# A change to a kernel

A Trainium2 kernel in raw Bass. Each change is traced through the code before it is run; then its result is given, and at the end why.

## The inputs

From the reference program:

~~~python
D_MODEL = 1024
BATCH = 1
SEQ = 2048
DEPTH = 2
CHUNK = 64
D_MIX = D_MODEL
N_GROUPS = 4
GROUP_W = D_MIX // N_GROUPS
HEAD_DIM = 64
N_HEADS_G = GROUP_W // HEAD_DIM
FOX_BLOCK = 128
SWA_WINDOW = 128
SWA_CHUNKS = SWA_WINDOW // CHUNK
SWA_KV_HEADS = 2
KV_W = SWA_KV_HEADS * HEAD_DIM
RWKV_LORA = 64
RWKV_PRE = 3 * GROUP_W + 2 * RWKV_LORA
CONV_WIDTH = 3
ROPE_THETA = 10000.0
EPS = 1e-6
RWKV_LN_EPS = 64e-5
IN_COLS = (GROUP_W, GROUP_W, GROUP_W, N_HEADS_G, GROUP_W,
           RWKV_PRE, GROUP_W,
           GROUP_W, KV_W, KV_W, GROUP_W,
           GROUP_W, GROUP_W, GROUP_W, GROUP_W)
D_IN = 3 * GROUP_W + N_HEADS_G + GROUP_W + RWKV_PRE + GROUP_W + GROUP_W + 2 * KV_W + GROUP_W + 4 * GROUP_W
kernel_name = "hybrid_fox_rwkv7_swa_shortconv_trunk"
_drawn_inputs = setup_inputs
def setup_inputs(seed: int = 0) -> dict:
    key = jax.random.key(seed)
    ks = jax.random.split(key, 24)
    f32 = jnp.float32
    L = DEPTH
    def nrm(k, shape, scale):
        return jax.random.normal(k, shape, f32) * scale
    return {
        "x": nrm(ks[0], (BATCH, SEQ, D_MODEL), 1.0),
        "norm_g": 1.0 + nrm(ks[1], (L, D_MODEL), 0.02),
        "w_in": nrm(ks[2], (L, D_MODEL, D_IN), D_MODEL ** -0.5),
        "fox_b_f": 2.0 + nrm(ks[3], (L, N_HEADS_G), 0.5),
        "fox_q_norm": 1.0 + nrm(ks[4], (L, HEAD_DIM), 0.02),
        "fox_k_norm": 1.0 + nrm(ks[5], (L, HEAD_DIM), 0.02),
        "rwkv_mu": jax.random.uniform(ks[6], (L, RWKV_PRE), f32),
        "rwkv_w0": -3.0 + nrm(ks[7], (L, GROUP_W), 0.5),
        "rwkv_w_up": nrm(ks[8], (L, RWKV_LORA, GROUP_W), 0.1 * RWKV_LORA ** -0.5),
        "rwkv_a0": nrm(ks[9], (L, GROUP_W), 0.1),
        "rwkv_a_up": nrm(ks[10], (L, RWKV_LORA, GROUP_W), 0.5 * RWKV_LORA ** -0.5),
        "rwkv_k_k": 0.85 + nrm(ks[11], (L, GROUP_W), 0.05),
        "rwkv_k_a": 1.0 + nrm(ks[12], (L, GROUP_W), 0.05),
        "rwkv_r_k": nrm(ks[13], (L, N_HEADS_G, HEAD_DIM), 0.1),
        "rwkv_ln_g": 1.0 + nrm(ks[14], (L, GROUP_W), 0.02),
        "rwkv_ln_b": nrm(ks[15], (L, GROUP_W), 0.02),
        "swa_sinks": nrm(ks[16], (L, N_HEADS_G), 0.5),
        "swa_q_norm": 1.0 + nrm(ks[17], (L, HEAD_DIM), 0.02),
        "swa_k_norm": 1.0 + nrm(ks[18], (L, HEAD_DIM), 0.02),
        "conv_w": nrm(ks[19], (L, CONV_WIDTH, GROUP_W), CONV_WIDTH ** -0.5),
        "w_out": nrm(ks[20], (L, D_MIX, D_MODEL), D_MIX ** -0.5),
    }
def setup_inputs(seed=0):
    import zlib
    import numpy as np
    out = dict(_drawn_inputs(seed))
    spreads = {}
    factors = {'fox_q_norm': 8.0,
     'fox_k_norm': 8.0,
     'rwkv_w_up': 8.0,
     'rwkv_a0': 3.029,
     'rwkv_k_k': 4.39,
     'rwkv_ln_g': 7.222,
     'rwkv_ln_b': 6.724,
     'swa_sinks': 8.0,
     'swa_q_norm': 8.0,
     'swa_k_norm': 8.0}
    for name, (base, spread) in spreads.items():
        noise = np.random.default_rng([zlib.crc32(name.encode()), seed]).standard_normal(out[name].shape)
        drawn = base * np.exp(spread * noise) if base else spread * noise
        out[name] = __import__('jax').numpy.asarray(drawn.astype(out[name].dtype))
    for name, factor in factors.items():
        out[name] = (out[name] * factor).astype(out[name].dtype)
    return out
~~~

## The kernel

This version passes the check below. Parts that the changes do not touch are left out, as marked.

~~~python
import concourse.bass as bass
from concourse import mybir
from contextlib import ExitStack
import numpy as np
F32 = mybir.dt.float32
F32R = mybir.dt.float32r
BF16 = mybir.dt.bfloat16
ALU = mybir.AluOpType
ACT = mybir.ActivationFunctionType
AX = mybir.AxisListType
L, T, DM = 2, 2048, 1024
GW, HD, NH = 256, 64, 4
DIN = 3972
KC = DM // 128
TB = 512
NB = T // TB
NT = T // 128
PAD = 64
CH = 64
R_FQ, R_FK, R_FV, R_FF, R_FG = 0, 256, 512, 768, 772
R_PRE, R_RG, R_SQ, R_SK, R_SV, R_SG = 1028, 1924, 2180, 2436, 2564, 2692
# ... lines 22 to 26 left out
def take(eng, sem, n):
    eng.wait_ge(sem, n)
    eng.sem_inc(sem, -n)
class Phase:
# ... lines 31 to 37 left out
    def sb(self, n, shape, dt=F32):
        return self.ctx.enter_context(self.nc.sbuf_tensor(f"{self.name}_{n}", shape, dt))
    def ps(self, n, shape, dt=F32):
        return self.ctx.enter_context(self.nc.psum_tensor(f"{self.name}_{n}", shape, dt))
    def sem(self, n):
        self.sems.append(self.nc.alloc_semaphore(f"{self.name}_{n}"))
        return self.sems[-1]
# ... lines 45 to 47 left out
def phase_load_x(nc, x, xT, consts, projT):
    with ExitStack() as ctx:
        P = Phase(nc, ctx, "lx")
        ident = P.sb("ident", [128, 128])
        xin, xo = P.sb("xin", [128, DM]), P.sb("xo", [128, KC, 128])
        zero = P.sb("zero", [128, PAD])
        pt = P.ps("pt", [128, KC, 128])
        c_in, x_in, t_done, o_rdy, st, z_rdy, z_st = (P.sem(n) for n in ("c_in", "x_in", "t_done", "o_rdy", "st", "z_rdy", "z_st"))
# ... lines 56 to 83 left out
def phase_store_x(nc, xT, out, consts):
    with ExitStack() as ctx:
        P = Phase(nc, ctx, "sx")
        ident = P.sb("ident", [128, 128])
        xin, xo = P.sb("xin", [128, KC, 128]), P.sb("xo", [128, DM])
        pt = P.ps("pt", [128, KC, 128])
        c_in, x_in, t_done, o_rdy, st = (P.sem(n) for n in ("c_in", "x_in", "t_done", "o_rdy", "st"))
# ... lines 91 to 112 left out
def phase_project(nc, l, xT, w_in, par, consts, projT):
    with ExitStack() as ctx:
        P = Phase(nc, ctx, "pj")
# ... lines 116 to 127 left out
        c_in, c_rdy, sq_rdy, ss_rdy, ss_free, var_rdy, sd_rdy, h_rdy, hi_rdy, sq_free, h_all = (
            P.sem(n) for n in ("c_in", "c_rdy", "sq_rdy", "ss_rdy", "ss_free", "var_rdy", "sd_rdy", "h_rdy", "hi_rdy", "sq_free", "h_all"))
# ... lines 130 to 142 left out
        def pairs(eng, body):
# ... lines 144 to 147 left out
            last = R_FG + (DIN - R_FG) // 256 * 256
# ... lines 149 to 151 left out
        def _(sp):
# ... lines 153 to 158 left out
            def body(r0, r1, m1):
                for q, r, m in ((0, r0, 128), (1, r1, m1)):
                    take(sp, raw_free[q], 1)
                    sp.dma_start(raw[q][:, :, 0:m], wl[:, bass.ds(r, m)].rearrange("(k p) c -> p k c", p=128)).then_inc(raw_in[q], 16)
                for q, r, m in ((0, r0, 128), (1, r1, m1)):
                    for b in range(NB):
                        take(sp, stage_rdy[b % 2], 1)
                        sp.dma_start(projT[bass.ds(r, m), PAD + b * TB:PAD + (b + 1) * TB], stage[b % 2][0:m, :]).then_inc(stage_st[b % 2], 16)
# ... lines 167 to 170 left out
        def _(act):
# ... lines 172 to 180 left out
            def body(r0, r1, m1):
                for q, m in ((0, 128), (1, m1)):
                    take(act, raw_in[q], 16)
                    take(act, w_free[q], 1)
                    nc.scalar.activation(w_hi[q][:, :, 0:m], raw[q][:, :, 0:m], ACT.Copy).then_inc(whi_rdy[q], 1)
            pairs(act, body)
        @block.gpsimd
        def _(pool):
# ... lines 189 to 198 left out
            def body(r0, r1, m1):
                for q, m in ((0, 128), (1, m1)):
                    take(pool, whi_rdy[q], 1)
                    ins = nc.gpsimd.tensor_tensor(w_lo[q][:, :, 0:m], raw[q][:, :, 0:m], w_hi[q][:, :, 0:m].bitcast(F32), ALU.subtract)
                    ins.then_inc(w_rdy[q], 1)
                    pool.drain().then_inc(raw_free[q], 1)
            pairs(pool, body)
        @block.tensor
        def _(pe):
# ... lines 208 to 219 left out
            def body(r0, r1, m1):
                for q, m in ((0, 128), (1, m1)):
                    take(pe, w_rdy[q], 1)
                    for b in range(NB):
                        take(pe, acc_free[b % 2], 1)
                        for k in range(KC):
                            cols = slice(b * TB, (b + 1) * TB)
                            nc.tensor.matmul(acc[b % 2][0:m, :], w_hi[q][:, k, 0:m], h_hi[:, k, cols], start=(k == 0), stop=False)
                            nc.tensor.matmul(acc[b % 2][0:m, :], w_hi[q][:, k, 0:m], h_lo[:, k, cols], start=False, stop=False)
                            ins = nc.tensor.matmul(acc[b % 2][0:m, :], w_lo[q][:, k, 0:m], h_hi[:, k, cols], start=False, stop=(k == KC - 1))
                        ins.then_inc(acc_rdy[b % 2], 1)
                    pe.drain().then_inc(w_free[q], 1)
            pairs(pe, body)
        @block.vector
        def _(v):
            v.wait_ge(c_in, 32)
            v.sem_inc(ss_free, 1)
            v.sem_inc(acc_free[0], 1)
            v.sem_inc(acc_free[1], 1)
            with v.Fori(0, NB // 2) as i:
                for q in range(2):
                    take(v, ss_rdy, 1)
                    nc.vector.tensor_scalar(rst[:], ss[:], 1.0 / DM, EPS, ALU.mult, ALU.add).then_inc(var_rdy, 1)
                    take(v, sd_rdy, 1)
                    nc.vector.reciprocal(rst[:], rst[:]).then_inc(ss_free, 1)
# ... lines 245 to 249 left out
            def body(r0, r1, m1):
                for q, m in ((0, 128), (1, m1)):
                    for b in range(NB):
                        take(v, acc_rdy[b % 2], 1)
                        take(v, stage_st[b % 2], 16)
                        nc.vector.tensor_copy(stage[b % 2][0:m, :], acc[b % 2][0:m, :]).then_inc(stage_rdy[b % 2], 1)
                        v.drain().then_inc(acc_free[b % 2], 1)
            v.sem_inc(stage_st[0], 16)
            v.sem_inc(stage_st[1], 16)
            pairs(v, body)
def phase_rwkv_prep(nc, l, projT, par, lora, consts, rw, pend):
    with ExitStack() as ctx:
        P = Phase(nc, ctx, "rp")
# ... lines 263 to 270 left out
        pw, pa, pk, pb = (P.ps(n, [128, 2, TB]) for n in ("pw", "pa", "pk", "pb"))
        c_in, p_in, xs_rdy, th_rdy, lora_rdy, t_rdy, cum_rdy, exp_rdy, sqk_rdy, ssk_rdy, sdk_rdy, rk_rdy, bs_rdy, out_rdy, st, pre_free, pst = (
            P.sem(n) for n in ("c_in", "p_in", "xs_rdy", "th_rdy", "lora_rdy", "t_rdy", "cum_rdy", "exp_rdy", "sqk_rdy", "ssk_rdy", "sdk_rdy", "rk_rdy", "bs_rdy", "out_rdy", "st", "pre_free", "pst"))
        half_rdy = P.sem("half_rdy")
        block = ctx.enter_context(nc.Block())
        @block.sync
        def _(sp):
# ... lines 278 to 281 left out
            with sp.Fori(0, NB) as i:
                take(sp, pre_free, 1)
                sp.dma_start(pre[:], projT[R_PRE:R_PRE + 896, bass.ds(i * TB + (PAD - 1), TB + 1)].rearrange("(k p) t -> p k t", p=128)).then_inc(p_in, 16)
                take(sp, out_rdy, 1)
                for n, buf in enumerate((b["ta"], b["tr"], b["tb"], b["tk"], xs[:, 4:6, :], b["bv"])):
                    sp.dma_start(rw[n * GW:(n + 1) * GW, bass.ds(i * TB, TB)].rearrange("(k p) t -> p k t", p=128), buf[:, :, :]).then_inc(st, 16)
                sp.wait_ge(st, 96)
                sp.sem_inc(st, -96)
                sp.sem_inc(pre_free, 1)
# ... lines 291 to 293 left out
        def _(v):
            v.wait_ge(c_in, 64)
            nc.vector.tensor_scalar(half[:], pars[:], 0.5, None, ALU.mult).then_inc(half_rdy, 1)
            v.sem_inc(pre_free, 1)
            V = nc.vector
            r_, k_, v_ = xs[:, 0:2, :], xs[:, 2:4, :], xs[:, 4:6, :]
            with v.Fori(0, NB) as i:
# ... lines 301 to 319 left out
                V.tensor_tensor(b["cmp"][:], b["cum"][:], b["lw"][:], ALU.subtract).then_inc(cum_rdy, 1)
# ... lines 321 to 347 left out
        def _(act):
            act.wait_ge(half_rdy, 1)
            A = nc.scalar.activation
            with act.Fori(0, NB) as i:
                take(act, xs_rdy, 1)
                A(th[:], xs[0:64, 6, :], ACT.Tanh).then_inc(th_rdy, 1)
# ... lines 354 to 358 left out
                ins.then_inc(t_rdy, 1)
# ... lines 360 to 362 left out
                A(b["pq"][:], b["cmp"][:], ACT.Exp).then_inc(exp_rdy, 1)
                take(act, ssk_rdy, 1)
                A(b["nrm"][:], pk[:], ACT.Sqrt).then_inc(sdk_rdy, 1)
        @block.tensor
        def _(pe):
            pe.wait_ge(c_in, 64)
            M = nc.tensor.matmul
# ... lines 370 to 384 left out
def phase_rwkv_scan(nc, l, rw, pend, consts, masks, mixT):
    with ExitStack() as ctx:
        P = Phase(nc, ctx, "rs")
        ident = P.sb("ident", [128, 128])
# ... lines 389 to 401 left out
        S = P.sb("S", [64, 2, NH, 64])
        yst = P.sb("yst", [64, NH, 128])
        bk = P.ps("bk", [128, 8, 512])
        def bank(i, w=128):
# ... lines 406 to 408 left out
        sems = ("c_in", "i_in", "tok", "n_rdy", "mb", "mk", "tok_ev", "d_rdy", "x1_rdy", "ak_rdy", "p2_m", "p2t_m", "p2_a", "p2_d", "s3a", "s3d", "p4_a", "x2_d", "s4a", "s4d", "p8_a", "x3_d",
                "s5", "x4", "s6a", "s6d", "x4_a", "y_d", "s7", "x5", "s8a", "s8d", "x5_a", "y2_d", "s9", "x6", "q_m", "q_a", "wz_m", "wz_d", "g_m", "g_d", "s_m", "s_d", "s2_m", "s2_d", "y_m", "y_a", "y_st", "in_free", "i_ok", "p4t_d", "y_ev")
        s = {n: P.sem(n) for n in sems}
# ... lines 412 to 414 left out
        def _(sp):
            sp.dma_start(ident[:], consts[:, 0:128]).then_inc(s["c_in"], 16)
            sp.dma_start(mk[:], masks.rearrange("p (k t) -> p k t", t=128)[:, 0:6, :]).then_inc(s["c_in"], 16)
            sp.dma_start(pe_all[:], pend.rearrange("(h c) n -> c h n", c=64)).then_inc(s["c_in"], 16)
            with sp.Fori(0, NT) as t:
# ... lines 420 to 427 left out
                sp.dma_start(mixT[GW:2 * GW, cols].rearrange("(h c) t -> c h t", c=64), yst[:]).then_inc(s["y_st"], 16)
            sp.wait_ge(s["y_st"], 16)
        @block.tensor
        def _(pe):
            pe.wait_ge(s["c_in"], 48)
            pe.wait_ge(s["i_ok"], 1)
            M, Tr = nc.tensor.matmul, nc.tensor.transpose
# ... lines 435 to 538 left out
        def _(v):
# ... lines 540 to 545 left out
            v.sem_inc(s["in_free"], 1)
# ... lines 547 to 549 left out
            with v.Fori(0, NT) as t:
# ... lines 551 to 555 left out
                V.tensor_tensor(Dt[:], two34[:, :, 0, :], mask(3), ALU.mult).then_inc(s["d_rdy"], 1)
# ... lines 557 to 567 left out
                V.tensor_tensor(x1[:], two34[:, :, 1, :], px[:, :, 1, :], ALU.add).then_inc(s["x2_d"], 1)
# ... lines 569 to 586 left out
                v.sem_inc(s["in_free"], 1)
# ... lines 588 to 593 left out
        def _(act):
            act.wait_ge(s["i_ok"], 2)
            act.sem_inc(s["y_st"], 16)
            act.sem_inc(s["y_ev"], 1)
            C = nc.scalar.copy
            def tk(n, c=1):
                take(act, s[n], c)
            with act.Fori(0, NT) as t:
# ... lines 602 to 625 left out
def phase_head_norm(nc, l, projT, par, consts, rope, fa):
    with ExitStack() as ctx:
        P = Phase(nc, ctx, "hn")
        pars, gsc = P.sb("pars", [128, NPAR]), P.sb("gsc", [128, 7])
        bones, perm = P.sb("bones", [128, 128]), P.sb("perm", [128, 128])
        cs = P.sb("cs", [128, 2, T])
        x, sq, rs, sw = (P.sb(n, [128, T]) for n in ("x", "sq", "rs", "sw"))
        f, g, one, F4 = P.sb("f", [4, T]), P.sb("g", [4, T]), P.sb("one", [4, T]), P.sb("F4", [4, 4, T])
        ss, pr = P.ps("ss", [128, T]), P.ps("pr", [128, T])
        names = ("c_in", "f_in", "z_rdy", "e_rdy", "F_rdy", "F_st", "x_in", "sq_rdy", "ss_rdy", "v_rdy", "r_rdy", "y_rdy", "sw_rdy", "o_rdy", "st", "x_free")
        s = {n: P.sem(n) for n in names}
        block = ctx.enter_context(nc.Block())
        def tiles(eng, body):
            with eng.Fori(0, 4) as i:
                body(i * 128, i, False)
            with eng.Fori(0, 3) as i:
                body(i * 128 + R_SQ, i + 4, True)
        @block.sync
        def _(sp):
# ... lines 645 to 648 left out
            sp.dma_start(f[:], projT[R_FF:R_FF + 4, PAD:PAD + T]).then_inc(s["f_in"], 16)
            def body(row, j, rot):
                take(sp, s["x_free"], 1)
                sp.dma_start(x[:], projT[bass.ds(row, 128), PAD:PAD + T]).then_inc(s["x_in"], 16)
                take(sp, s["o_rdy"], 1)
                sp.dma_start(projT[bass.ds(row, 128), PAD:PAD + T], x[:]).then_inc(s["st"], 16)
                take(sp, s["st"], 16)
                sp.sem_inc(s["x_free"], 1)
            tiles(sp, body)
# ... lines 658 to 661 left out
        def _(act):
            A = nc.scalar.activation
            take(act, s["z_rdy"], 1)
            A(g[:], g[:], ACT.Exp, scale=-1.0)
            act.drain()
            A(g[:], g[:], ACT.Ln, bias=1.0).then_inc(s["e_rdy"], 1)
            def body(row, j, rot):
                take(act, s["x_in"], 16)
                A(sq[:], x[:], ACT.Square).then_inc(s["sq_rdy"], 1)
                take(act, s["v_rdy"], 1)
                A(rs[:], rs[:], ACT.Ln)
                act.drain()
                A(rs[:], rs[:], ACT.Exp, scale=-0.5).then_inc(s["r_rdy"], 1)
            tiles(act, body)
        @block.tensor
        def _(pe):
            pe.wait_ge(s["c_in"], 64)
            def body(row, j, rot):
                take(pe, s["sq_rdy"], 1)
                for c in range(NB):
                    ins = nc.tensor.matmul(ss[:, c * TB:(c + 1) * TB], bones[:], sq[:, c * TB:(c + 1) * TB], start=True, stop=True)
                ins.then_inc(s["ss_rdy"], 1)
                if rot:
                    take(pe, s["y_rdy"], 1)
                    for c in range(NB):
                        ins = nc.tensor.matmul(pr[:, c * TB:(c + 1) * TB], perm[:], x[:, c * TB:(c + 1) * TB], start=True, stop=True)
                    ins.then_inc(s["sw_rdy"], 1)
            tiles(pe, body)
        @block.vector
        def _(v):
            V = nc.vector
            v.wait_ge(s["c_in"], 64)
            v.sem_inc(s["x_free"], 1)
            V.tensor_copy(gsc[:], pars[:, C_GN:C_GN + 7])
            v.drain()
            for c in (0, 4):
                V.tensor_scalar(gsc[:, c:c + 2], gsc[:, c:c + 2], HD ** -0.5, None, ALU.mult)
            take(v, s["f_in"], 16)
            V.tensor_scalar(f[:], f[:], pars[0:4, C_BF:C_BF + 1], None, ALU.add)
# ... lines 701 to 705 left out
            V.scalar_tensor_tensor(f[:], f[:], 0.0, g[:], ALU.min, ALU.subtract)
            v.drain()
            V.tensor_tensor_scan(F4[:, 0, :], one[:], f[:], 0.0, ALU.mult, ALU.add)
            v.drain()
            V.tensor_scalar(F4[:, 3, :], F4[:, 0, :], -1.0, None, ALU.mult).then_inc(s["F_rdy"], 1)
            def body(row, j, rot):
                take(v, s["ss_rdy"], 1)
                V.tensor_scalar(rs[:], ss[:], 1.0 / HD, EPS, ALU.mult, ALU.add).then_inc(s["v_rdy"], 1)
                take(v, s["r_rdy"], 1)
                ins = V.scalar_tensor_tensor(x[:], x[:], gsc[:, bass.ds(j, 1)], rs[:], ALU.mult, ALU.mult)
                if not rot:
                    ins.then_inc(s["o_rdy"], 1)
                    return
                v.drain().then_inc(s["y_rdy"], 1)
                take(v, s["sw_rdy"], 1)
                V.tensor_tensor(sw[:], pr[:], cs[:, 1, :], ALU.mult)
                V.tensor_tensor(x[:], x[:], cs[:, 0, :], ALU.mult)
                v.drain()
                V.tensor_tensor(x[:], x[:], sw[:], ALU.add).then_inc(s["o_rdy"], 1)
            tiles(v, body)
def phase_fox(nc, l, projT, fa, consts, mixT):
    with ExitStack() as ctx:
        P = Phase(nc, ctx, "fx")
        ident, cm = P.sb("ident", [128, 128]), P.sb("cm", [128, 128])
# ... lines 730 to 747 stand in the diff
            sp.dma_start(cm[:], consts[:, 1024:1152]).then_inc(s["c_in"], 16)
            with sp.Fori(0, NH) as h:
                take(sp, s["in_free"], 1)
                tok = slice(PAD, PAD + T)
                sp.dma_start(vc[:], projT[bass.ds(h * HD + R_FV, HD), tok]).then_inc(s["in"], 16)
                sp.dma_start(qs[0:64, :], projT[bass.ds(h * HD, HD), tok]).then_inc(s["in"], 16)
                sp.dma_start(ks[0:64, :], projT[bass.ds(h * HD + R_FK, HD), tok]).then_inc(s["in"], 16)
                sp.dma_start(qs[64:66, :], fa[bass.ds(h * 4, 2), :]).then_inc(s["in"], 16)
                sp.dma_start(ks[64:66, :], fa[bass.ds(h * 4 + 2, 2), :]).then_inc(s["in"], 16)
# ... lines 757 to 807 stand in the diff
            V = nc.vector
            v.wait_ge(s["c_in"], 32)
            V.tensor_copy(identb[:], ident[:])
# ... lines 811 to 854 stand in the diff
    with ExitStack() as ctx:
        P = Phase(nc, ctx, "sw")
        KW = 192
# ... lines 858 to 968 stand in the diff
        pars, bones = P.sb("pars", [128, NPAR]), P.sb("bones", [128, 128])
        wo_hi, wo_lo = P.sb("wo_hi", [128, KC, DM], F32R), P.sb("wo_lo", [128, KC, DM], F32R)
        raw = P.sb("raw", [128, DM])
        y, g, th = (P.sb(n, [128, KC, TB]) for n in ("y", "g", "th"))
        cv = P.sb("cv", [128, 3, 2, TB + 2])
        bv, sq = P.sb("bv", [128, 2, TB]), P.sb("sq", [128, 2, TB])
        m_hi, m_lo = P.sb("m_hi", [128, KC, TB], F32R), P.sb("m_lo", [128, KC, TB], F32R)
        stage = [P.sb(f"stage{q}", [128, TB]) for q in range(2)]
        pm, pv = P.ps("pm", [128, 2, TB]), P.ps("pv", [128, 2, TB])
        acc = [P.ps(f"acc{q}", [128, TB]) for q in range(2)]
        names = ("c_in", "raw_in", "raw_free", "rhi", "w_all", "y_in", "y_free", "g_in", "cv_in", "th_rdy", "u_rdy", "pm_rdy", "sq_rdy", "pv_rdy", "v_rdy", "r_rdy", "mix_rdy", "hi_rdy", "lo_rdy", "m_free", "x_st", "x_free", "x_in", "st_all", "y_in2")
        s = {n: P.sem(n) for n in names}
        acc_rdy = [P.sem(f"acc_rdy{q}") for q in range(2)]
        acc_free = [P.sem(f"acc_free{q}") for q in range(2)]
        stage_in = [P.sem(f"stage_in{q}") for q in range(2)]
        stage_rdy = [P.sem(f"stage_rdy{q}") for q in range(2)]
        stage_st = [P.sem(f"stage_st{q}") for q in range(2)]
        block = ctx.enter_context(nc.Block())
        wl = lay(w_out, l)
        @block.sync
        def _(sp):
            sp.dma_start(pars[:], lay(par, l)).then_inc(s["c_in"], 16)
            sp.dma_start(bones[:], consts[:, 256:384]).then_inc(s["c_in"], 16)
            def load_block(i):
                cols, pcols = bass.ds(i * TB, TB), bass.ds(i * TB + PAD, TB)
                take(sp, s["y_free"], 1)
                sp.dma_start(y[:, 0:6, :], mixT[0:768, cols].rearrange("(k p) t -> p k t", p=128)).then_inc(s["y_in"], 16)
                sp.dma_start(bv[:], rw[5 * GW:6 * GW, cols].rearrange("(k p) t -> p k t", p=128)).then_inc(s["y_in"], 16)
                for n, r in enumerate((R_CB, R_CC, R_CX)):
                    sp.dma_start(cv[:, n], projT[r:r + GW, bass.ds(i * TB + (PAD - 2), TB + 2)].rearrange("(k p) t -> p k t", p=128)).then_inc(s["y_in"], 16)
                for n, r in enumerate((R_FG, R_RG, R_SG, R_CG)):
                    sp.dma_start(g[:, 2 * n:2 * n + 2, :], projT[r:r + GW, pcols].rearrange("(k p) t -> p k t", p=128)).then_inc(s["g_in"], 16)
            with sp.Fori(0, KC) as k:
                take(sp, s["raw_free"], 1)
                sp.dma_start(raw[:], wl[bass.ds(k * 128, 128), :]).then_inc(s["raw_in"], 16)
            with sp.Fori(0, NB) as i:
                load_block(i)
                cols = bass.ds(i * TB, TB)
# ... lines 1007 to 1020 left out
        def _(act):
            A = nc.scalar.activation
            with act.Fori(0, KC) as k:
                take(act, s["raw_in"], 16)
                A(wo_hi[:, bass.ds(k, 1), :].rearrange("p a n -> p (a n)"), raw[:], ACT.Copy).then_inc(s["rhi"], 1)
            with act.Fori(0, NB) as i:
                take(act, s["g_in"], 64)
                A(th[:], g[:], ACT.Tanh, scale=0.5).then_inc(s["th_rdy"], 1)
                take(act, s["v_rdy"], 1)
                A(sq[:], sq[:], ACT.Ln)
                act.drain()
                A(sq[:], sq[:], ACT.Exp, scale=-0.5).then_inc(s["r_rdy"], 1)
                take(act, s["mix_rdy"], 1)
                take(act, s["m_free"], 1)
                A(m_hi[:], y[:], ACT.Copy).then_inc(s["hi_rdy"], 1)
        @block.gpsimd
        def _(pool):
            pool.sem_inc(s["raw_free"], 1)
            with pool.Fori(0, KC) as k:
                take(pool, s["rhi"], 1)
                sl = wo_hi[:, bass.ds(k, 1), :].rearrange("p a n -> p (a n)")
                nc.gpsimd.tensor_tensor(wo_lo[:, bass.ds(k, 1), :].rearrange("p a n -> p (a n)"), raw[:], sl.bitcast(F32), ALU.subtract).then_inc(s["raw_free"], 1)
            pool.drain().then_inc(s["w_all"], 1)
            pool.sem_inc(s["y_free"], 1)
            with pool.Fori(0, NB) as i:
                take(pool, s["hi_rdy"], 1)
                nc.gpsimd.tensor_tensor(m_lo[:], y[:], m_hi[:].bitcast(F32), ALU.subtract).then_inc(s["lo_rdy"], 1)
                pool.drain().then_inc(s["y_free"], 1)
        @block.tensor
        def _(pe):
            M = nc.tensor.matmul
            pe.wait_ge(s["c_in"], 32)
            pe.wait_ge(s["w_all"], 1)
            pe.sem_inc(s["m_free"], 1)
            with pe.Fori(0, NB) as i:
# ... lines 1056 to 1060 left out
                for p in range(2):
                    ins = M(pv[:, p, :], bones[:], sq[:, p, :], start=True, stop=True)
# ... lines 1063 to 1075 left out
        def _(v):
            V = nc.vector
            v.wait_ge(s["c_in"], 32)
            for q in range(2):
                v.sem_inc(acc_free[q], 1)
                v.sem_inc(stage_st[q], 16)
            with v.Fori(0, NB) as i:
# ... lines 1083 to 1088 left out
                for w in (1, 0):
                    v.drain()
                    for p in range(2):
                        V.scalar_tensor_tensor(y[:, 6 + p, :], cv[:, 1, p, w:TB + w], pars[:, C_CW + 2 * w + p:C_CW + 2 * w + p + 1], y[:, 6 + p, :], ALU.mult, ALU.add)
# ... lines 1093 to 1095 left out
                V.scalar_tensor_tensor(y[:, 2:4, :], pm[:], -1.0 / HD, y[:, 2:4, :], ALU.mult, ALU.add)
# ... lines 1097 to 1099 left out
                V.tensor_scalar(sq[:], pv[:], 1.0 / HD, LN_EPS, ALU.mult, ALU.add).then_inc(s["v_rdy"], 1)
# ... lines 1101 to 1103 left out
                for p in range(2):
                    V.tensor_scalar(y[:, 2 + p, :], y[:, 2 + p, :], pars[:, C_LG + p:C_LG + p + 1], pars[:, C_LB + p:C_LB + p + 1], ALU.mult, ALU.add)
# ... lines 1106 to 1111 left out
                for d in range(KC):
# ... lines 1113 to 1115 left out
                    V.tensor_tensor(stage[q][:], acc[q][:], stage[q][:], ALU.add).then_inc(stage_rdy[q], 1)
                    v.drain().then_inc(acc_free[q], 1)
def hybrid_trunk(nc, x, w_in, w_out, par, lora, consts, masks, rope, out, layers=L, debug=None):
    def dram(n, shape):
        return nc.dram_tensor(n, shape, F32, kind="ExternalOutput" if debug else "Internal").ap()
    xT, mixT = dram("xT", (DM, T)), dram("mixT", (DM, T))
    projT = dram("projT", (DIN, PAD + T))
# ... lines 1123 to 1155 left out
def pack_parameters(a):
# ... lines 1157 to 1163 left out
    parts = [cols(n) for n in ("norm_g", "rwkv_mu", "rwkv_w0", "rwkv_a0", "rwkv_k_k", "rwkv_k_a", "rwkv_r_k", "rwkv_ln_g", "rwkv_ln_b")]
# ... lines 1165 to 1184 left out
~~~

## The check

Each version is built for the chip and then run in the instruction-level simulator with its race detector on. The run must end, and the outputs must be finite and agree with the reference within bounds. A version can fail by a data race, a semaphore race, a deadlock, NaN or inf, wrong values, a read of memory that it has not written, or a refusal by the build. The simulator fills memory that was never written with NaN and refuses most reads of bytes that still belong to an earlier tile.

## Change 1, to the kernel above

~~~diff
--- before.py
+++ after.py
@@ -730,18 +730,31 @@
         identb, cmb = P.sb("identb", [128, 128], BF16), P.sb("cmb", [128, 128], BF16)
         qs, ks, vc = P.sb("qs", [66, T]), P.sb("ks", [66, T]), P.sb("vc", [64, T])
         vs = P.sb("vs", [128, NT, HD])
-        prob = [P.sb(f"prob{q}", [128, T]) for q in range(2)]
-        pts = P.sb("pts", [128, NT, 128])
-        nm, ls, on = P.sb("nm", [128, 2]), P.sb("ls", [128, 2]), P.sb("on", [128, HD])
+        UK = 8
+        prob = [P.sb(f"prob{q}", [128, UK * 128]) for q in range(3)]
+        pts = [P.sb(f"pts{q}", [128, UK, 128]) for q in range(2)]
+        nm, ls, sc, nr, lr = (P.sb(n, [128, 4, 2]) for n in ("nm", "ls", "sc", "nr", "lr"))
+        on = P.sb("on", [128, 2, HD])
         yo = P.sb("yo", [64, T])
-        S = P.ps("S", [128, T])
+        S = P.ps("S", [128, 2, UK * 128])
         pt = [P.ps(f"pt{q}", [128, 4, 128]) for q in range(2)]
         O, OT = P.ps("O", [128, 512]), P.ps("OT", [64, 512])
-        names = ("c_in", "cb_rdy", "in", "in_free", "v_tr", "v_ev", "s_rdy", "m_rdy", "p_rdy", "o_rdy", "on_rdy", "ot_rdy", "yo_rdy", "yo_st", "ot_free")
+        names = ("c_in", "cb_rdy", "in", "in_free", "v_tr", "v_ev", "s_rdy", "m_rdy", "d_rdy", "sc_rdy", "o_rdy", "o_free", "on_rdy", "ot_rdy", "yo_rdy", "yo_st", "ot_free")
         s = {n: P.sem(n) for n in names}
         pt_rdy = [P.sem(f"pt_rdy{q}") for q in range(2)]
-        pt_free = [P.sem(f"pt_free{q}") for q in range(2)]
+        pt_ev = P.sem("pt_ev")
+        p_rdy, ls_rdy = P.sem("p_rdy"), P.sem("ls_rdy")
+        prob_free = [P.sem(f"prob_free{q}") for q in range(3)]
         block = ctx.enter_context(nc.Block())
+        units = []
+        for t in range(NT):
+            parts = [(0, t + 1)] if t < UK else [(0, UK), (UK, t + 1)]
+            units += [(t, p, a, b, p == len(parts) - 1) for p, (a, b) in enumerate(parts)]
+        NU = len(units)
+        assert NU % 6 == 0
+        def groups(u):
+            t, p, a, b, last = units[u]
+            return [(g, a + 4 * g, min(a + 4 * g + 4, b)) for g in range((b - a + 3) // 4)]
         @block.sync
         def _(sp):
             sp.dma_start(ident[:], consts[:, 0:128]).then_inc(s["c_in"], 16)
@@ -757,51 +770,63 @@
                 take(sp, s["yo_rdy"], 1)
                 sp.dma_start(mixT[bass.ds(h * HD, HD), :], yo[:]).then_inc(s["yo_st"], 16)
             sp.wait_ge(s["yo_st"], 16)
-        def groups(t):
-            return [range(g, min(g + 4, t + 1)) for g in range(0, t + 1, 4)]
         @block.tensor
         def _(pe):
             M, Tr = nc.tensor.matmul, nc.tensor.transpose
             pe.wait_ge(s["c_in"], 32)
             pe.wait_ge(s["cb_rdy"], 1)
-            def qk(t):
-                n = (t + 1) * 128
+            def qk(u):
+                t, p, a, b, last = units[u]
+                n = (b - a) * 128
                 for c in range(0, n, 512):
                     w = min(512, n - c)
-                    M(S[:, c:c + w], qs[:, t * 128:(t + 1) * 128], ks[:, c:c + w], start=True, stop=(c + w < n))
-                M(S[:, n - 128:n], identb[:], cmb[:], start=False, stop=True).then_inc(s["s_rdy"], 1)
-            def pv(t, g, js, last):
-                take(pe, pt_free[g % 2], 1)
-                for j in js:
-                    ins = M(O[:, 0:HD], pts[:, j, :], vs[:, j, :], start=(j == 0), stop=(j == t))
+                    ins = M(S[:, u % 2, c:c + w], qs[:, t * 128:(t + 1) * 128], ks[:, a * 128 + c:a * 128 + c + w], start=True, stop=(c + w < n or not last))
+                if last:
+                    ins = M(S[:, u % 2, n - 128:n], identb[:], cmb[:], start=False, stop=True)
+                ins.then_inc(s["s_rdy"], 1)
+            def transpose_p(u):
+                for g, j0, j1 in groups(u):
+                    a = units[u][2]
+                    for j in range(j0, j1):
+                        ins = Tr(pt[g][:, j - j0, :], prob[u % 3][:, (j - a) * 128:(j - a + 1) * 128], ident[:])
+                    ins.then_inc(pt_rdy[g], 1)
+                pe.drain().then_inc(prob_free[u % 3], 1)
+            def pv(u):
+                t, p, a, b, last = units[u]
+                if p == 0:
+                    take(pe, s["o_free"], 1)
+                for g, j0, j1 in groups(u):
+                    for j in range(j0, j1):
+                        ins = M(O[:, p * HD:(p + 1) * HD], pts[u % 2][:, j - a, :], vs[:, j, :], start=(j == a), stop=(j == b - 1))
                 if last:
                     ins.then_inc(s["o_rdy"], 1)
-            def out_t():
+            def out_t(t):
                 take(pe, s["on_rdy"], 1)
                 take(pe, s["ot_free"], 1)
-                Tr(OT[:, 0:128], on[:], ident[:]).then_inc(s["ot_rdy"], 1)
+                Tr(OT[:, 0:128], on[:, t % 2, :], ident[:]).then_inc(s["ot_rdy"], 1)
             with pe.Fori(0, NH) as h:
                 take(pe, s["in"], 80)
                 for j in range(NT):
-                    ins = Tr(S[:, j * HD:(j + 1) * HD], vc[:, j * 128:(j + 1) * 128], ident[0:64, 0:64])
+                    ins = Tr(S[:, 0, j * HD:(j + 1) * HD], vc[:, j * 128:(j + 1) * 128], ident[0:64, 0:64])
                 ins.then_inc(s["v_tr"], 1)
                 take(pe, s["v_ev"], 1)
                 qk(0)
-                for t in range(NT):
-                    take(pe, s["p_rdy"], 1)
-                    if t + 1 < NT:
-                        qk(t + 1)
-                    if t > 0:
-                        out_t()
-                    gr = groups(t)
-                    for g, js in enumerate(gr):
-                        for j in js:
-                            ins = Tr(pt[g % 2][:, j % 4, :], prob[t % 2][:, j * 128:(j + 1) * 128], ident[:])
-                        ins.then_inc(pt_rdy[g % 2], 1)
-                        if g > 0:
-                            pv(t, g - 1, gr[g - 1], False)
-                    pv(t, len(gr) - 1, gr[-1], True)
-                out_t()
+                qk(1)
+                for u in range(NU):
+                    take(pe, p_rdy, 1)
+                    if u + 2 < NU:
+                        qk(u + 2)
+                    if u > 1 and units[u - 2][4]:
+                        out_t(units[u - 2][0])
+                    if u > 0:
+                        take(pe, pt_ev, len(groups(u - 1)))
+                    transpose_p(u)
+                    if u > 0:
+                        pv(u - 1)
+                out_t(units[NU - 2][0]) if units[NU - 2][4] else None
+                take(pe, pt_ev, len(groups(NU - 1)))
+                pv(NU - 1)
+                out_t(units[NU - 1][0])
                 pe.drain().then_inc(s["in_free"], 1)
         @block.vector
         def _(v):
@@ -811,44 +836,83 @@
             V.tensor_copy(cmb[:], cm[:])
             v.drain().then_inc(s["cb_rdy"], 1)
             v.sem_inc(s["in_free"], 1)
-            def row_max(t):
+            v.sem_inc(s["o_free"], 1)
+            def row_max(u):
+                t, p, a, b, last = units[u]
                 take(v, s["s_rdy"], 1)
-                V.tensor_reduce(nm[:, t % 2:t % 2 + 1], S[:, 0:(t + 1) * 128], AX.X, ALU.max, negate=True).then_inc(s["m_rdy"], 1)
+                V.tensor_reduce(nm[:, t % 4, p:p + 1], S[:, u % 2, 0:(b - a) * 128], AX.X, ALU.max, negate=True).then_inc(s["m_rdy"], 1)
+                if p == 1:
+                    v.drain()
+                    V.tensor_tensor(nr[:, t % 4, 0:1], nm[:, t % 4, 0:1], nm[:, t % 4, 1:2], ALU.min)
+                    v.drain()
+                    V.tensor_scalar(nr[:, t % 4, :], nm[:, t % 4, :], nr[:, t % 4, 0:1], -1.0, ALU.subtract, ALU.mult).then_inc(s["d_rdy"], 1)
+            def out_row(t):
+                q = t % 4
+                take(v, ls_rdy, 1)
+                take(v, s["o_rdy"], 1)
+                if t < UK:
+                    V.reciprocal(lr[:, q, 0:1], ls[:, q, 0:1])
+                    v.drain()
+                    V.tensor_scalar(on[:, t % 2, :], O[:, 0:HD], lr[:, q, 0:1], None, ALU.mult).then_inc(s["on_rdy"], 1)
+                else:
+                    take(v, s["sc_rdy"], 1)
+                    V.tensor_tensor(lr[:, q, :], ls[:, q, :], sc[:, q, :], ALU.mult)
+                    v.drain()
+                    V.tensor_tensor(lr[:, q, 0:1], lr[:, q, 0:1], lr[:, q, 1:2], ALU.add)
+                    v.drain()
+                    V.reciprocal(lr[:, q, 0:1], lr[:, q, 0:1])
+                    v.drain()
+                    V.tensor_scalar(sc[:, q, :], sc[:, q, :], lr[:, q, 0:1], None, ALU.mult)
+                    v.drain()
+                    V.tensor_scalar(on[:, t % 2, :], O[:, 0:HD], sc[:, q, 0:1], None, ALU.mult)
+                    v.drain()
+                    V.scalar_tensor_tensor(on[:, t % 2, :], O[:, HD:2 * HD], sc[:, q, 1:2], on[:, t % 2, :], ALU.mult, ALU.add).then_inc(s["on_rdy"], 1)
+                v.drain().then_inc(s["o_free"], 1)
             with v.Fori(0, NH) as h:
                 take(v, s["v_tr"], 1)
-                V.tensor_copy(vs[:], S[:, 0:NT * HD].rearrange("p (j c) -> p j c", j=NT)).then_inc(s["v_ev"], 1)
+                V.tensor_copy(vs[:], S[:, 0, 0:NT * HD].rearrange("p (j c) -> p j c", j=NT)).then_inc(s["v_ev"], 1)
                 row_max(0)
-                for t in range(NT):
-                    if t + 1 < NT:
-                        row_max(t + 1)
-                    for g, js in enumerate(groups(t)):
-                        take(v, pt_rdy[g % 2], 1)
-                        V.tensor_copy(pts[:, js[0]:js[-1] + 1, :], pt[g % 2][:, 0:len(js), :]).then_inc(pt_free[g % 2], 1)
-                    take(v, s["o_rdy"], 1)
-                    V.reciprocal(ls[:, t % 2:t % 2 + 1], ls[:, t % 2:t % 2 + 1])
-                    v.drain()
-                    V.tensor_scalar(on[:], O[:, 0:HD], ls[:, t % 2:t % 2 + 1], None, ALU.mult).then_inc(s["on_rdy"], 1)
+                for u in range(NU):
+                    if u + 1 < NU:
+                        row_max(u + 1)
+                    for g, j0, j1 in groups(u):
+                        take(v, pt_rdy[g], 1)
+                        V.tensor_copy(pts[u % 2][:, 4 * g:4 * g + j1 - j0, :], pt[g][:, 0:j1 - j0, :]).then_inc(pt_ev, 1)
+                    if u > 0 and units[u - 1][4]:
+                        out_row(units[u - 1][0])
+                out_row(NT - 1)
         @block.scalar
         def _(act):
+            A = nc.scalar.activation
             act.sem_inc(s["yo_st"], 16)
             act.sem_inc(s["ot_free"], 1)
-            def exps(t):
+            for q in range(3):
+                act.sem_inc(prob_free[q], 1)
+            def exps(u):
+                t, p, a, b, last = units[u]
                 take(act, s["m_rdy"], 1)
-                n = (t + 1) * 128
-                nc.scalar.activation(prob[t % 2][:, 0:n], S[:, 0:n], ACT.Exp, bias=nm[:, t % 2:t % 2 + 1], accum_out=ls[:, t % 2:t % 2 + 1])
-                act.drain().then_inc(s["p_rdy"], 1)
+                take(act, prob_free[u % 3], 1)
+                n = (b - a) * 128
+                A(prob[u % 3][:, 0:n], S[:, u % 2, 0:n], ACT.Exp, bias=nm[:, t % 4, p:p + 1], accum_out=ls[:, t % 4, p:p + 1])
+                act.drain().then_inc(p_rdy, 1)
+                if last:
+                    if p == 1:
+                        take(act, s["d_rdy"], 1)
+                        A(sc[:, t % 4, :], nr[:, t % 4, :], ACT.Exp).then_inc(s["sc_rdy"], 1)
+                    act.drain().then_inc(ls_rdy, 1)
             def out_ev(t):
                 take(act, s["ot_rdy"], 1)
                 nc.scalar.copy(yo[:, t * 128:(t + 1) * 128], OT[:, 0:128]).then_inc(s["ot_free"], 1)
             with act.Fori(0, NH) as h:
                 exps(0)
-                for t in range(NT):
-                    if t == 1:
-                        take(act, s["yo_st"], 16)
-                    if t > 0:
-                        out_ev(t - 1)
-                    if t + 1 < NT:
-                        exps(t + 1)
+                take(act, s["yo_st"], 16)
+                for u in range(NU):
+                    if u + 1 < NU:
+                        exps(u + 1)
+                    if u > 1 and units[u - 2][4]:
+                        out_ev(units[u - 2][0])
+                if units[NU - 2][4]:
+                    out_ev(units[NU - 2][0])
                 out_ev(NT - 1)
                 act.drain().then_inc(s["yo_rdy"], 1)
 def phase_swa(nc, l, projT, par, consts, masks, mixT):
@@ -858,111 +922,153 @@
         ident, pars = P.sb("ident", [128, 128]), P.sb("pars", [128, NPAR])
         mks = P.sb("mks", [128, 2, KW])
         cur = P.sb("cur", [128, KW])
-        q, k, vc = P.sb("q", [64, NH, 128]), P.sb("k", [64, 2, KW]), P.sb("vc", [64, 2, KW])
-        va, vb = P.sb("va", [128, 2, HD]), P.sb("vb", [64, 2, HD])
-        sc, pb = P.sb("sc", [128, NH, KW]), P.sb("pb", [128, NH, KW])
-        mx, nm, es, ls = (P.sb(n, [128, NH]) for n in ("mx", "nm", "es", "ls"))
+        two = range(2)
+        q, k, vc = ([P.sb(f"{n}{e}", [64, w, c]) for e in two] for n, w, c in (("q", NH, 128), ("k", 2, KW), ("vc", 2, KW)))
+        va, vb = [P.sb(f"va{e}", [128, 2, HD]) for e in two], [P.sb(f"vb{e}", [64, 2, HD]) for e in two]
+        sc, pb = ([P.sb(f"{n}{e}", [128, NH, KW]) for e in two] for n in ("sc", "pb"))
+        mx, nm, es, ls = ([P.sb(f"{n}{e}", [128, NH]) for e in two] for n in ("mx", "nm", "es", "ls"))
         pa_t, pb_t = P.sb("pa_t", [128, NH, 128]), P.sb("pb_t", [64, NH, 128])
-        on, yo = P.sb("on", [128, NH * HD]), P.sb("yo", [128, 2, 128])
+        on, yo = [P.sb(f"on{e}", [128, NH * HD]) for e in two], [P.sb(f"yo{e}", [128, 2, 128]) for e in two]
         S = P.ps("S", [128, 2, 512])
         TA, TB_, O, V_, OT = P.ps("TA", [128, 512]), P.ps("TB", [64, 512]), P.ps("O", [128, 512]), P.ps("V", [128, 512]), P.ps("OT", [128, 512])
-        names = ("c_in", "in", "in_free", "s_rdy", "v_tr", "m_rdy", "p_rdy", "va_rdy", "t_rdy", "tt_rdy", "ta_d", "tb_a", "o_rdy", "on_rdy", "ot_rdy", "yo_rdy", "yo_st")
+        names = ("c_in", "s_rdy", "s_free", "v_tr", "v_ev", "m_rdy", "p_rdy", "t_rdy", "tt_rdy", "ta_d", "tb_a", "o_rdy", "on_rdy", "ot_rdy", "ot_free")
         s = {n: P.sem(n) for n in names}
+        s_in, in_free, yo_rdy, yo_st = ([P.sem(f"{n}{e}") for e in two] for n in ("in", "in_free", "yo_rdy", "yo_st"))
         block = ctx.enter_context(nc.Block())
+        def loop(eng, first, body):
+            first()
+            with eng.Fori(0, NT // 2 - 1) as i:
+                body(i * 2, 0, True)
+                body(i * 2 + 1, 1, True)
+            body(NT - 2, 0, True)
+            body(NT - 1, 1, False)
         @block.sync
         def _(sp):
             sp.dma_start(ident[:], consts[:, 0:128]).then_inc(s["c_in"], 16)
             sp.dma_start(pars[:], lay(par, l)).then_inc(s["c_in"], 16)
             sp.dma_start(mks[:], masks[:, 768:768 + 2 * KW].rearrange("p (k t) -> p k t", k=2)).then_inc(s["c_in"], 16)
-            with sp.Fori(0, NT) as t:
-                take(sp, s["in_free"], 1)
-                sp.dma_start(q[:], projT[R_SQ:R_SQ + GW, bass.ds(t * 128 + PAD, 128)].rearrange("(h c) t -> c h t", c=64)).then_inc(s["in"], 16)
-                sp.dma_start(k[:], projT[R_SK:R_SK + 128, bass.ds(t * 128 + (PAD - CH), KW)].rearrange("(h c) t -> c h t", c=64)).then_inc(s["in"], 16)
-                sp.dma_start(vc[:], projT[R_SV:R_SV + 128, bass.ds(t * 128 + (PAD - CH), KW)].rearrange("(h c) t -> c h t", c=64)).then_inc(s["in"], 16)
-                take(sp, s["yo_rdy"], 1)
-                sp.dma_start(mixT[2 * GW:3 * GW, bass.ds(t * 128, 128)].rearrange("(k p) t -> p k t", p=128), yo[:]).then_inc(s["yo_st"], 16)
-            sp.wait_ge(s["yo_st"], 16)
+            def load(t, e):
+                take(sp, in_free[e], 1)
+                sp.dma_start(q[e][:], projT[R_SQ:R_SQ + GW, bass.ds(t * 128 + PAD, 128)].rearrange("(h c) t -> c h t", c=64)).then_inc(s_in[e], 16)
+                sp.dma_start(k[e][:], projT[R_SK:R_SK + 128, bass.ds(t * 128 + (PAD - CH), KW)].rearrange("(h c) t -> c h t", c=64)).then_inc(s_in[e], 16)
+                sp.dma_start(vc[e][:], projT[R_SV:R_SV + 128, bass.ds(t * 128 + (PAD - CH), KW)].rearrange("(h c) t -> c h t", c=64)).then_inc(s_in[e], 16)
+            def store(t, e):
+                take(sp, yo_rdy[e], 1)
+                sp.dma_start(mixT[2 * GW:3 * GW, bass.ds(t * 128, 128)].rearrange("(k p) t -> p k t", p=128), yo[e][:]).then_inc(yo_st[e], 16)
+            load(0, 0)
+            load(1, 1)
+            with sp.Fori(0, NT // 2 - 1) as i:
+                for e in two:
+                    load(i * 2 + (2 + e), e)
+                    store(i * 2 + e, e)
+            for e in two:
+                store(NT - 2 + e, e)
+            for e in two:
+                sp.wait_ge(yo_st[e], 16)
         @block.tensor
         def _(pe):
             M, Tr = nc.tensor.matmul, nc.tensor.transpose
             pe.wait_ge(s["c_in"], 48)
-            with pe.Fori(0, NT) as t:
-                take(pe, s["in"], 48)
-                for h in range(NH):
-                    ins = M(S[:, h // 2, (h % 2) * KW:(h % 2 + 1) * KW], q[:, h, :], k[:, h // 2, :], start=True, stop=True)
+            def scores(e, first=False):
+                take(pe, s_in[e], 48)
+                take(pe, s["s_free"], 1)
+                for h in range(NH):
+                    ins = M(S[:, h // 2, (h % 2) * KW:(h % 2 + 1) * KW], q[e][:, h, :], k[e][:, h // 2, :], start=True, stop=True)
                 ins.then_inc(s["s_rdy"], 1)
-                for g in range(2):
-                    Tr(V_[:, g * HD:(g + 1) * HD], vc[:, g, 0:128], ident[0:64, 0:64])
-                for g in range(2):
-                    ins = Tr(V_[0:64, 128 + g * HD:128 + (g + 1) * HD], vc[:, g, 128:KW], ident[0:64, 0:64])
+                if not first:
+                    take(pe, s["v_ev"], 1)
+                for g in two:
+                    Tr(V_[:, g * HD:(g + 1) * HD], vc[e][:, g, 0:128], ident[0:64, 0:64])
+                for g in two:
+                    ins = Tr(V_[0:64, 128 + g * HD:128 + (g + 1) * HD], vc[e][:, g, 128:KW], ident[0:64, 0:64])
                 ins.then_inc(s["v_tr"], 1)
-                pe.drain().then_inc(s["in_free"], 1)
+                pe.drain().then_inc(in_free[e], 1)
+            def body(t, e, nxt):
+                if nxt:
+                    scores(1 - e)
                 take(pe, s["p_rdy"], 1)
                 for h in range(NH):
-                    Tr(TA[:, h * 128:(h + 1) * 128], pb[:, h, 0:128], ident[:])
-                for h in range(NH):
-                    ins = Tr(TB_[:, h * 128:(h + 1) * 128], pb[:, h, 128:KW], ident[:])
+                    Tr(TA[:, h * 128:(h + 1) * 128], pb[e][:, h, 0:128], ident[:])
+                for h in range(NH):
+                    ins = Tr(TB_[:, h * 128:(h + 1) * 128], pb[e][:, h, 128:KW], ident[:])
                 ins.then_inc(s["t_rdy"], 1)
                 pe.drain().then_inc(s["tt_rdy"], 1)
+                if not nxt:
+                    take(pe, s["v_ev"], 1)
                 take(pe, s["ta_d"], 1)
                 take(pe, s["tb_a"], 1)
                 for h in range(NH):
-                    M(O[:, h * HD:(h + 1) * HD], pa_t[:, h, :], va[:, h // 2, :], start=True, stop=False)
-                    ins = M(O[:, h * HD:(h + 1) * HD], pb_t[:, h, :], vb[:, h // 2, :], start=False, stop=True)
+                    M(O[:, h * HD:(h + 1) * HD], pa_t[:, h, :], va[e][:, h // 2, :], start=True, stop=False)
+                    ins = M(O[:, h * HD:(h + 1) * HD], pb_t[:, h, :], vb[e][:, h // 2, :], start=False, stop=True)
                 ins.then_inc(s["o_rdy"], 1)
                 take(pe, s["on_rdy"], 1)
-                for p in range(2):
-                    ins = Tr(OT[:, p * 128:(p + 1) * 128], on[:, p * 128:(p + 1) * 128], ident[:])
+                take(pe, s["ot_free"], 1)
+                for p in two:
+                    ins = Tr(OT[:, p * 128:(p + 1) * 128], on[e][:, p * 128:(p + 1) * 128], ident[:])
                 ins.then_inc(s["ot_rdy"], 1)
+            loop(pe, lambda: scores(0, True), body)
         @block.vector
         def _(v):
             V = nc.vector
             v.wait_ge(s["c_in"], 48)
             V.tensor_copy(cur[:], mks[:, 0, :])
-            v.sem_inc(s["in_free"], 1)
+            for e in two:
+                v.sem_inc(in_free[e], 1)
+            v.sem_inc(s["s_free"], 1)
             v.drain()
             sink = pars[:, C_SINK:C_SINK + NH]
-            with v.Fori(0, NT) as t:
+            def maxima(e):
                 take(v, s["s_rdy"], 1)
-                V.tensor_tensor(sc[:].rearrange("p (b h) k -> p b h k", b=2), S[:, :, 0:2 * KW].rearrange("p b (h k) -> p b h k", h=2),
+                V.tensor_tensor(sc[e][:].rearrange("p (b h) k -> p b h k", b=2), S[:, :, 0:2 * KW].rearrange("p b (h k) -> p b h k", h=2),
                                 cur[:].rearrange("p (a b k) -> p a b k", a=1, b=1).to_broadcast([128, 2, 2, KW]), ALU.add)
-                v.drain()
+                v.drain().then_inc(s["s_free"], 1)
                 V.tensor_copy(cur[:], mks[:, 1, :])
-                V.tensor_reduce(mx[:], sc[:], AX.X, ALU.max)
-                v.drain()
-                V.tensor_tensor(mx[:], mx[:], sink, ALU.max)
-                v.drain()
-                V.tensor_scalar(nm[:], mx[:], -1.0, None, ALU.mult)
-                V.tensor_tensor(es[:], sink, mx[:], ALU.subtract)
+                V.tensor_reduce(mx[e][:], sc[e][:], AX.X, ALU.max)
+                v.drain()
+                V.tensor_tensor(mx[e][:], mx[e][:], sink, ALU.max)
+                v.drain()
+                V.tensor_scalar(nm[e][:], mx[e][:], -1.0, None, ALU.mult)
+                V.tensor_tensor(es[e][:], sink, mx[e][:], ALU.subtract)
                 v.drain().then_inc(s["m_rdy"], 1)
                 take(v, s["v_tr"], 1)
-                V.tensor_copy(va[:], V_[:, 0:128].rearrange("p (g c) -> p g c", g=2))
-                V.tensor_copy(vb[:], V_[0:64, 128:256].rearrange("p (g c) -> p g c", g=2))
+                V.tensor_copy(va[e][:], V_[:, 0:128].rearrange("p (g c) -> p g c", g=2))
+                V.tensor_copy(vb[e][:], V_[0:64, 128:256].rearrange("p (g c) -> p g c", g=2))
+                v.drain().then_inc(s["v_ev"], 1)
+            def body(t, e, nxt):
+                if nxt:
+                    maxima(1 - e)
                 take(v, s["t_rdy"], 1)
-                V.tensor_copy(pa_t[:], TA[:].rearrange("p (h q) -> p h q", h=NH))
-                v.drain().then_inc(s["ta_d"], 1)
-                V.tensor_tensor(ls[:], ls[:], es[:], ALU.add)
-                v.drain()
-                V.reciprocal(ls[:], ls[:])
+                V.tensor_copy(pa_t[:], TA[:].rearrange("p (h q) -> p h q", h=NH)).then_inc(s["ta_d"], 1)
+                V.tensor_tensor(ls[e][:], ls[e][:], es[e][:], ALU.add)
+                v.drain()
+                V.reciprocal(ls[e][:], ls[e][:])
                 v.drain()
                 take(v, s["o_rdy"], 1)
-                V.tensor_tensor(on[:].rearrange("p (h c) -> p h c", h=NH), O[:, 0:NH * HD].rearrange("p (h c) -> p h c", h=NH),
-                                ls[:].rearrange("p (h o) -> p h o", o=1).to_broadcast([128, NH, HD]), ALU.mult).then_inc(s["on_rdy"], 1)
+                V.tensor_tensor(on[e][:].rearrange("p (h c) -> p h c", h=NH), O[:, 0:NH * HD].rearrange("p (h c) -> p h c", h=NH),
+                                ls[e][:].rearrange("p (h o) -> p h o", o=1).to_broadcast([128, NH, HD]), ALU.mult).then_inc(s["on_rdy"], 1)
+            loop(v, lambda: maxima(0), body)
         @block.scalar
         def _(act):
             A = nc.scalar.activation
-            act.sem_inc(s["yo_st"], 16)
-            with act.Fori(0, NT) as t:
+            for e in two:
+                act.sem_inc(yo_st[e], 16)
+            act.sem_inc(s["ot_free"], 1)
+            def exps(e):
                 take(act, s["m_rdy"], 1)
-                A(es[:], es[:], ACT.Exp)
-                for h in range(NH):
-                    A(pb[:, h, :], sc[:, h, :], ACT.Exp, bias=nm[:, h:h + 1], accum_out=ls[:, h:h + 1])
+                A(es[e][:], es[e][:], ACT.Exp)
+                for h in range(NH):
+                    A(pb[e][:, h, :], sc[e][:, h, :], ACT.Exp, bias=nm[e][:, h:h + 1], accum_out=ls[e][:, h:h + 1])
                 act.drain().then_inc(s["p_rdy"], 1)
+            def body(t, e, nxt):
+                if nxt:
+                    exps(1 - e)
                 take(act, s["tt_rdy"], 1)
                 nc.scalar.copy(pb_t[:], TB_[:].rearrange("p (h q) -> p h q", h=NH)).then_inc(s["tb_a"], 1)
                 take(act, s["ot_rdy"], 1)
-                take(act, s["yo_st"], 16)
-                nc.scalar.copy(yo[:], OT[:, 0:256].rearrange("p (k q) -> p k q", k=2)).then_inc(s["yo_rdy"], 1)
+                take(act, yo_st[e], 16)
+                nc.scalar.copy(yo[e][:], OT[:, 0:256].rearrange("p (k q) -> p k q", k=2)).then_inc(yo_rdy[e], 1)
+                act.drain().then_inc(s["ot_free"], 1)
+            loop(act, lambda: exps(0), body)
 def phase_out(nc, l, projT, rw, w_out, par, consts, mixT, xT):
     with ExitStack() as ctx:
         P = Phase(nc, ctx, "ou")
~~~

### Trace

1. Hunks in order.
- Fox allocation: `prob` becomes 3 × [128,1024], `pts` becomes 2 × [128,8,128], statistics become [128,4,2], `on` is doubled and `S` is [128,2,1024]. New semaphores are `d_rdy`, `sc_rdy`, `o_free`, `pt_ev`, `ls_rdy` and `prob_free[3]`, with a `units` list.
- Fox PE: `qk` runs two units ahead, and `pv` runs one unit behind the transposes.
- Fox DVE: `row_max` works per unit and `out_row` merges two partial softmaxes.
- Fox ACT: `exps` works per unit and also computes the merge factors. The `yo_st` take moves to after `exps(0)`.
- SWA: inputs and work buffers are doubled, `loop` peels the last two tiles, and `s_free`, `v_ev`, `ot_free` and parity semaphores are added.

2. Unit table. Tiles t=0..7 give u=0..7, all last. Tiles t=8..15 give u=8..23, with even u as part 0 and odd u as part 1 (last). NU is 24, so the assertion holds, and u%2 and u%3 realign at each head. Each unit has at most 8 blocks, so at most two groups of 4. That matches `pt[0]` and `pt[1]`.

3. Space. Fox PSUM holds S 8 KiB (4 banks), pt 2 banks, O 1 and OT 1, which is exactly 8 banks. SWA uses S 2 plus five others, 7 banks. Fox SBUF drops `prob` from 16 to 12 KiB, and `pts` stays at 8 KiB. SWA grows modestly.

4. Fox scores. Is `S[:, u % 2]` overwritten early? `qk(u+2)` follows `take(pe, p_rdy, 1)` for u, and `p_rdy` comes from an ACT drain after the exponential. That exponential follows `m_rdy`, raised by the reduce of the same region. DVE reducing u+1 while ACT reads u touches other banks. The value transposes fill `S[:, 0, 0:1024]`, and `qk(0)` waits for `v_ev`. For a unit that is not last every chunk stops itself. For a last unit the mask matmul with `start=False` follows the start matmul in the same bank. For u=9 (t=8, n=128) that is one chunk, then the mask.

5. Fox probability and transposes. `exps(3)` takes `prob_free[0]` a second time, which PE raises by drain after `transpose_p(0)`. `pt[g]` is rewritten by `transpose_p(u)` only after `take(pe, pt_ev, len(groups(u - 1)))`. `pts[u % 2]` is rewritten after `pt_rdy` of u, while its previous reader `pv(u-2)` was issued on PE before that transpose. The Trainium skill's TensorE page states that matmuls start and end in program order, so the increment on `transpose_p(u)` covers it.

6. O bank. Part 1 starts at columns 64:128 with `start=True`. By the PSUM page of the Trainium skill this clears written-bits over the bank but not data, and part 0's group is already finished. Part 0 of the next tile takes `o_free`, raised by a drain after `out_row` has read O. No collision remains there.

7. Merge arithmetic. `nm` holds −m. `nr[0]` becomes the minimum, −M. Then (nm−(−M))·(−1) = m−M, whose exponential is the factor. lr = Σ ls·factor, inverted and multiplied into `sc`. The output is O0·sc0 + O1·sc1, which is right. One instruction has output `nr[:, t % 4, :]` overlapping its own scalar `nr[:, t % 4, 0:1]`. The Trainium skill describes a pointer scalar as one value per partition, converted on load and broadcast, so element 0's write does not change it. Each dependent DVE pair has a `v.drain()` between.

8. Ring of four statistics. `row_max` for t+4 needs `qk` at least four units later, past PE's take of p_rdy for t. `out_row(t)` precedes it in DVE order, and ACT learns of that through `m_rdy`. `sc` and `ls` are therefore not overwritten under a reader.

9. Fox trips for deadlock. At u=0, PE takes p_rdy, issues qk(2) and transposes; DVE has done row_max(1) and copies. At u=1, PE takes p_rdy, issues qk(3), takes pt_ev, transposes and runs pv(0); DVE does row_max(2), the copy, then out_row(0). At u=2, `out_t(0)` finds `on_rdy`; ACT has done exps(2) and, at its own u=2, exps(3) and then out_ev(0). At the end, u=23 does out_t(14); units[22] is not last; pv(23) and out_t(15) follow. DVE did out_row(14) at u=22 and ends with 15. ACT gives out_ev(14), then 15. All counts are 16, and `prob_free`, `o_free` and `ot_free` are back at 1 per head.

10. Is `on` safe? `out_row(t+2)` needs pv of that tile, which PE issues after `out_t(t)`. It is safe. `yo` is first written after `take(act, s["yo_st"], 16)`, so the previous head's store has ended.

11. Do semaphores now hold several tokens? Yes: qk(0) and qk(1) can put `s_rdy` at 2, `m_rdy` and `p_rdy` can reach 2, and `ls_rdy` can reach 3. Could a wait be met by the wrong increment? Each has one incrementing engine and one taking engine, and its increments follow that engine's completion order (drains on ACT, ordered matmuls on PE), so the n-th take cannot pass before the n-th increment. `prob_free`, seeded by ACT and raised by PE, is split by slot. `in_free`, seeded by DVE and raised by PE, is split by parity. `o_free`, `s_free` and `ot_free` are seeded by the engine that later raises them. A very strict detector remains a risk.

12. SWA inputs. load(0) and load(1) precede the loop; seven trips load tiles 2..15 and store 0..13; two stores follow. `s_in[e]` collects 48 from one parity only, and the next load of it waits for `in_free[e]`, raised after PE has consumed that parity. DMA tokens never mix.

13. SWA PSUM. `scores(1)` takes `s_free`, raised by the drain after the sum reads S. V_ is rewritten after `v_ev`: 15 takes in `scores`, one in the last body, 16 increments. That same take publishes `va[e]` and `vb[e]` before their matmuls. TA and TB are guarded by `ta_d` and `tb_a`, O by `on_rdy`, and OT by `ot_free` after an ACT drain.

14. SWA doubled buffers. `maxima` of t+2 needs `s_rdy` of t+2, from scores issued in PE body t+1, after PE consumed p_rdy, the transposes and the O matmuls of t. This covers `sc`, `pb`, `va`, `nm`. `ls` and `es` are read in DVE body t, before that `maxima` in DVE order. `yo[e]` waits for `yo_st[e]`: a seed of 16, then one store per two tiles.

15. SWA deadlock check. At t=0, PE scores(1) needs load(1), which SP issues before its loop, and DVE maxima(0). DVE maxima(1) and ACT exps(1) follow, then the tail of t=0. SP blocks on store(0) with tile 2 already loaded, and load(3) follows that store, before scores(3) is needed. The last body has `nxt` False on all three engines.

16. Weighing. No unordered access, cycle or wrong value was found. The riskiest new access is the rewrite of `S[:, u % 2]` by `qk(u + 2)`, closed by `take(pe, p_rdy, 1)`. The residual doubt is the multi-token semaphores of step 11, which single in-order producers make sound. The forecast is a pass.

Verdict before the run: it passes the check (chance of passing: 71 in 100).

### Result

The version passed the check.

## Why change 1 passed

A near version failed with a data race:

~~~text
PsumBankConflict: PSUM bank conflict (core 0): PE WRITE(fx_pt0) and the earlier DVE READ(fx_pt0) both use PSUM bank 4, partitions 0-31, and nothing orders them: the earlier instruction is DVE instruction #704 and engine PE is only synchronized with DVE instructions through #703.
Prior Instruction I-3056 : DVE TensorCopy out=[dt.float32@fx_pts0_set:[[1024, 128], [1, 128]]] in=[dt.float32@fx_pt0_set:[[512, 128], [1, 128]]]  update:S[fx_pt_free0]++1
[cut]
~~~

From that version to this one (the hunks that bear on the fault; 10 others are left out):

~~~diff
--- before.py
+++ after.py
@@ -743,5 +743,5 @@
         s = {n: P.sem(n) for n in names}
         pt_rdy = [P.sem(f"pt_rdy{q}") for q in range(2)]
-        pt_free = [P.sem(f"pt_free{q}") for q in range(2)]
+        pt_ev = P.sem("pt_ev")
         p_rdy, ls_rdy = P.sem("p_rdy"), P.sem("ls_rdy")
         prob_free = [P.sem(f"prob_free{q}") for q in range(3)]
@@ -797,5 +797,4 @@
                     take(pe, s["o_free"], 1)
                 for g, j0, j1 in groups(u):
-                    take(pe, pt_free[g], 1)
                     for j in range(j0, j1):
                         ins = M(O[:, p * HD:(p + 1) * HD], pts[u % 2][:, j - a, :], vs[:, j, :], start=(j == a), stop=(j == b - 1))
@@ -820,8 +819,11 @@
                     if u > 1 and units[u - 2][4]:
                         out_t(units[u - 2][0])
+                    if u > 0:
+                        take(pe, pt_ev, len(groups(u - 1)))
                     transpose_p(u)
                     if u > 0:
                         pv(u - 1)
                 out_t(units[NU - 2][0]) if units[NU - 2][4] else None
+                take(pe, pt_ev, len(groups(NU - 1)))
                 pv(NU - 1)
                 out_t(units[NU - 1][0])
@@ -876,5 +878,5 @@
                     for g, j0, j1 in groups(u):
                         take(v, pt_rdy[g], 1)
-                        V.tensor_copy(pts[u % 2][:, 4 * g:4 * g + j1 - j0, :], pt[g][:, 0:j1 - j0, :]).then_inc(pt_free[g], 1)
+                        V.tensor_copy(pts[u % 2][:, 4 * g:4 * g + j1 - j0, :], pt[g][:, 0:j1 - j0, :]).then_inc(pt_ev, 1)
                     if u > 0 and units[u - 1][4]:
                         out_row(units[u - 1][0])
~~~

The easiest place to break is `pt[g]`, which has one PSUM bank per group and is rewritten for every unit that has that group. At u=1, `transpose_p(1)` writes `pt[0]` again, while the DVE copy of unit 0 may still be reading it. The line that prevents this is `take(pe, pt_ev, len(groups(u - 1)))`, placed before `transpose_p(u)`. It collects one increment per group copy of unit u-1.

The near version had `take(pe, pt_free[g], 1)` inside `pv`, and `pv(u - 1)` follows `transpose_p(u)`. The PE therefore waited for the copy only after overwriting its source. The message matches: DVE instruction #704 is I-3056, a 128-column copy from `fx_pt0` to `fx_pts0` that updates `fx_pt_free0`, and the PE is synchronized only through #703. The size and the even slot point to unit 0, so the PE write is likely in `transpose_p(1)`. The deciding rule comes from the message (an unordered pair on one bank and quadrant). The Trainium skill's PSUM page agrees, for it tells authors to guard by bank × quadrant.

The edit's other hunks are not printed here, and the near run stopped before showing what they prevent (not run).

On a chip. No chip run of this version is shown, and a pass in the simulator leaves that open.

The trace in hindsight. The forecast was right. Step 5 decided it: it names `take(pe, pt_ev, len(groups(u - 1)))` as the guard on `pt[g]`, the exact pair in the near message. Steps 8 and 13 close the two neighbouring hazards, four statistics slots and `V_` after `v_ev`; 15 takes plus one for 16 increments recounts correctly. Step 16 ranked `S[:, u % 2]` as riskiest, but `pt[g]` is where the near version failed. 

The pass settles, for the simulator, step 11's doubt about several tokens on one semaphore. Step 7's overlap of `nr` with its own scalar was an inference, since the Trainium skill does not treat that overlap; the pass settles it in the simulator only.

To carry over. When a software pipeline moves the consumer matmuls one unit behind the transposes, check that the wait for the evacuation copy stands before the next transpose into the same PSUM bank, not only before the matmul that reads the copied data.
